# A change to a kernel

A Trainium2 kernel in raw Bass. Each change is traced through the code before it is run; then its result is given, and at the end why.

## The inputs

From the reference program:

~~~python
D_MODEL = 1024
BATCH = 1
SEQ = 512
DEPTH = 1
LRU_WIDTH = 512
LRU_BLOCKS = 8
LRU_BD = LRU_WIDTH // LRU_BLOCKS
LRU_C = 8.0
CONV_W = 4
DIFF_HEADS = 4
DIFF_HD = 64
DIFF_QBLK = 128
SWA_HEADS = 8
SWA_KV_HEADS = 2
SWA_GROUP = SWA_HEADS // SWA_KV_HEADS
SWA_HD = 64
WINDOW = 128
SWA_BLK = WINDOW
N_BRANCHES = 3
BRANCH_WIDTH = 512
REL_BUCKETS = 32
REL_MAX_DIST = 128
N_ATTN_HEADS = DIFF_HEADS + SWA_HEADS
N_EXPERTS = 32
TOP_K = 4
D_FF = 1024
SWIGLU_LIMIT = 7.0
SWIGLU_ALPHA = 1.702
MOE_BLK = 128
NORM_EPS = 1e-6
NEG_INF = -1e30
IN_SPLITS = (LRU_WIDTH, LRU_WIDTH,
             DIFF_HEADS * 2 * DIFF_HD, DIFF_HEADS * 2 * DIFF_HD, DIFF_HEADS * 2 * DIFF_HD,
             SWA_HEADS * SWA_HD, SWA_KV_HEADS * SWA_HD, SWA_KV_HEADS * SWA_HD,
             N_BRANCHES * D_MODEL)
IN_WIDTH = sum(IN_SPLITS)
DN_HEADS = 8
DN_HEAD_DIM = 64
DN_WIDTH = DN_HEADS * DN_HEAD_DIM
DN_CONV = 3
DN_CHUNK = 64
ATT_GROUPS = ((128, 1), (512, 4), (2048, 16))
N_GROUPS = 3
def setup_inputs(seed=0):
    out = dict(first_inputs(seed))
    for name, value in second_inputs(seed + 1).items():
        if name != "x":
            out[name + "_2"] = value
    return out
def setup_inputs(seed=0):
    import zlib
    import numpy as np
    out = dict(_drawn_inputs(seed))
    spreads = {}
    factors = {'norm_mix': 5.698,
     'norm_ffn': 2.866,
     'conv_b': 3.281,
     'lru_ba': 8.0,
     'lru_bx': 8.0,
     'diff_qnorm': 8.0,
     'diff_knorm': 8.0,
     'diff_lambda': 4.247,
     'diff_subln': 38.121,
     'swa_qnorm': 8.0,
     'swa_knorm': 8.0,
     'swa_sinks': 200.0,
     'b_router': 14.574,
     'b1': 8.0,
     'b2': 42.304,
     'dn_out_norm_w_2': 21.092,
     'attn_q_norm_w_2': 23.759,
     'attn_k_norm_w_2': 22.407,
     'norm2_w_2': 6.488}
    for name, (base, spread) in spreads.items():
        noise = np.random.default_rng([zlib.crc32(name.encode()), seed]).standard_normal(out[name].shape)
        drawn = base * np.exp(spread * noise) if base else spread * noise
        out[name] = jnp.asarray(drawn.astype(out[name].dtype))
    for name, factor in factors.items():
        out[name] = (out[name] * factor).astype(out[name].dtype)
    return out
~~~

## The kernel

This version passes the check below. Parts that the changes do not touch are left out, as marked.

~~~python
from contextlib import ExitStack, contextmanager
import math
import numpy as np
import concourse.bass as bass
from concourse import mybir
F32 = mybir.dt.float32
U32 = mybir.dt.uint32
I32 = mybir.dt.int32
F32R = mybir.dt.float32r
ACT = mybir.ActivationFunctionType
ALU = mybir.AluOpType
AX = mybir.AxisListType
P = 128
T = 512
TT = T // P
D = 1024
DK = D // P
# ... lines 18 to 21 left out
HD = 64
# ... lines 23 to 25 left out
FFC = 2816 // P
# ... lines 27 to 51 left out
    half = slice(0, HD)
# ... lines 53 to 121 left out
    a = np.asarray(a)[0]
    out = np.zeros((P, BC, P), np.float32)
    for h in range(8):
        r = HD * (h % 2)
        out[r:r + HD, h // 2, r:r + HD] = a[h]
    return out.reshape(P, -1)
def twin(nc, stack, name, shape):
# ... lines 129 to 136 stand in the diff
    def __init__(self, nc, ctx):
        self.nc = nc
        self.buf, self.part = twin(nc, ctx, "weight_ring", [P, 12, UNIT_F])
        self.loaded = [ctx.enter_context(nc.semaphore(f"weights_loaded{s}")) for s in range(8)]
        self.used = ctx.enter_context(nc.semaphore("weights_used"))
        self.rounded = ctx.enter_context(nc.semaphore("weights_rounded"))
        self.split = ctx.enter_context(nc.semaphore("weights_split"))
# ... lines 144 to 172 left out
    def load(self, sp, n):
        for _ in range(n):
# ... lines 175 to 179 left out
            if t - self.base >= self.slots:
                sp.wait_ge(self.used, t - self.base - self.slots + 1)
# ... lines 182 to 192 left out
    def ahead(self, who, eng, upto):
        end = len(self.units) if self.limit is None else self.limit
        while self.done[who] <= upto and self.done[who] < end:
# ... lines 196 to 199 left out
            if who == "act":
                eng.wait_ge(self.loaded[self.slot(t)], self.landed(t))
                if t - self.base >= self.slots // 2:
                    eng.wait_ge(self.used, t - self.base - self.slots // 2 + 1)
# ... lines 204 to 214 left out
def cols_of(w, k, c0, n=P):
    return w[0][:, k, c0:c0 + n], w[1][:, k, c0:c0 + n]
def build(nc, a, out):
    ctx = ExitStack()
    with ctx:
        dma_ok = ctx.enter_context(nc.allow_non_contiguous_dma(reason="weight tiles are strided"))
        ring = WeightRing(nc, ctx)
        def sb(stack, name, shape, dt=F32):
            return stack.enter_context(nc.sbuf_tensor(name, shape, dt))
# ... lines 224 to 229 left out
        ps = ctx.enter_context(nc.psum_tensor("ps", [P, 8, 512], F32))
# ... lines 231 to 258 left out
        for half in range(2):
# ... lines 260 to 264 left out
        ring.add_pair(wide(w_in, 2560), DK, 512, by_rows=False)
# ... lines 266 to 296 left out
        for j in range(FFC):
            ring.add([up[:, :, g, P * j:P * j + P] for g in range(2)], DK, 2 * P)
        for j in range(FFC // 2):
# ... lines 300 to 304 left out
        def reset_ring():
            nums = [s.num for s in ring.loaded + [ring.used, ring.rounded, ring.split]]
# ... lines 307 to 313 left out
        with stage("small_loaded", "x_loaded", "cond_rounded", "cond_ready", "row_ready", "row_copied", "picked", "gate_ready", "gate_copied", "mod_added") as (
# ... lines 315 to 352 left out
            def _(pe):
# ... lines 354 to 371 left out
                for g in range(3):
                    for c in range(DK):
# ... lines 374 to 380 left out
                        last.then_inc(ring.used if c < DK - 1 else row_ready, 1)
                        if c == DK - 1:
                            pe.wait_ge(row_ready, g + 1)
                            nc.tensor.nop().then_inc(ring.used, 1)
# ... lines 385 to 405 left out
        ring.slots = 4
        ring.restart(mix_at)
        def norm_stage(hT, scale, shift, hi=None, lo=None, preload=0):
            with stage("root_ready", "rows_ready", "turned", "turn_copied", "rounded") as (
# ... lines 410 to 415 left out
                def _(act):
# ... lines 417 to 423 left out
                    for k in range(DK):
                        act.wait_ge(turned, k + 1)
                        nc.scalar.activation(hT[:, k, :], ps[:, k % 4, :], ACT.Identity, scale=scale(k),
                                             bias=shift(k) if shift else 0.0).then_inc(turn_copied, 1)
                        if hi is not None:
                            act.wait_ge(turn_copied, k + 1)
                            nc.scalar.activation(hi[:, k, :], hT[:, k, :], ACT.Copy).then_inc(rounded, 1)
                @block.vector
                def _(dve):
# ... lines 433 to 440 left out
                    if hi is not None:
                        for k in range(DK):
                            dve.wait_ge(rounded, k + 1)
                            nc.vector.tensor_tensor(lo[:, k, :], hT[:, k, :], hi[:, k, :], ALU.subtract)
# ... lines 445 to 457 left out
        hT = (hT_hi, hT_lo)
        norm_stage(hT_full, lambda k: mod_cols[:, 8 + k:9 + k], lambda k: mod_cols[:, k:k + 1], *hT, preload=ring.slots)
        def project(hT, tiles, act_scratch):
            groups = [(ti, g) for ti, gs in enumerate(tiles) for g in gs]
            norms = [n for n, (_, g) in enumerate(groups) if g[0] == "norm"]
            unit_of, units = [], 0
            for gs in tiles:
                token = gs[0][0] == "token"
                unit_of += [units + (1 if token else gi // 2) for gi in range(len(gs))]
                units += 2 if token else (len(gs) + 1) // 2
            first_unit = ring.taken
            with stage("group_ready", "squared", "summed", "rooted", "bank_free0", "bank_free1", "bank_free2",
# ... lines 470 to 476 left out
                def _(pe):
# ... lines 478 to 484 left out
                    for gs in tiles:
                        if gs[0][0] == "token":
# ... lines 487 to 489 left out
                            for half in range(2):
                                w = ring.take(pe)
                                for t, g in enumerate(gs):
                                    if n + t >= 4 and half == 0:
                                        freed(pe, n + t - 4)
                                    for k in range(4):
                                        c = 4 * half + k
                                        last = product(nc, ps[:, (n + t) % 4, :], (g[1](hT[0], c), g[1](hT[1], c)), cols_of(w, k, 0, 512),
# ... lines 498 to 500 left out
                                if half == 0:
                                    last.then_inc(ring.used, 1)
                            n += 4
                            pe.wait_ge(group_ready, n)
                            nc.tensor.nop().then_inc(ring.used, 1)
                            continue
                        for gi, g in enumerate(gs):
                            if gi % 2 == 0:
                                w = ring.take(pe)
                            if n >= 4:
# ... lines 511 to 523 stand in the diff
                        sum_heads(m)
                @block.scalar
                def _(act):
                    def root(m):
                        act.wait_ge(summed, m + 1)
                        if m >= 2:
                            freed(act, norms[m - 2])
                        g = groups[norms[m]][1]
# ... lines 532 to 580 left out
        with stage("lru_loaded", "lam_exp", "lam_abs", "lam_ln", "group_ready", "raw_ready", "conv_ready", "gates_ready", "gates_done", "decay_ready",
# ... lines 582 to 589 left out
                sp.wait_ge(lru_loaded, 32)
            @block.tensor
            def _(pe):
                w = None
                def prod(n):
                    nonlocal w
                    if n % 2 == 0:
                        w = ring.take(pe)
# ... lines 598 to 606 stand in the diff
                    if c == 0:
                        pe.wait_ge(lru_loaded, 32)
                    pe.wait_ge(conv_ready, c + 1)
                    if c >= 2:
                        pe.wait_ge(gates_done, 2 * c - 2)
                    at = 4 + 2 * (c % 2)
                    nc.tensor.matmul(ps[:, at, :], lru_w[:, 0, c, :], xc[:, c, :], start=True, stop=True)
                    nc.tensor.matmul(ps[:, at + 1, :], lru_w[:, 1, c, :], xc[:, c, :], start=True, stop=True).then_inc(gates_ready, 1)
                for n in range(8):
                    prod(n)
# ... lines 617 to 693 left out
        def attention(units, stats, s_buf, p_turned):
# ... lines 695 to 701 left out
            with stage("scores_ready", "scores_read", "maxima_ready", "exps_ready", "probs_ready", "turned", "turned_read",
# ... lines 703 to 737 left out
                def _(act):
                    for i in range(N + 2):
# ... lines 740 to 745 left out
                        if i < N:
# ... lines 747 to 749 left out
                            if u.get("sinks") is not None:
# ... lines 751 to 758 left out
                def _(dve):
# ... lines 760 to 768 left out
                    for i in range(N + 3):
                        if i < N:
# ... lines 771 to 779 left out
                            if u.get("sinks") is None:
# ... lines 781 to 790 left out
                        if 1 <= i <= N:
# ... lines 792 to 797 left out
                            if u.get("sinks") is not None:
# ... lines 799 to 804 left out
                            if u.get("lam") is None:
# ... lines 806 to 815 left out
        def lay_out(elements, batches, units, subs=(), after=(), room_after=None, out_after=None, gate_after=None, lse=False):
            jobs, N = {}, len(units)
            def job(name, engine, length, rank, *needs):
                jobs[name] = (engine, length, rank, [x for x in needs if x is not None])
            steps_of = [BC if x["kind"] == "branch" else DK for x in elements]
            last = lambda e: ("prod", e, steps_of[e] - 1)
            by_kind = lambda kind: [e for e, x in enumerate(elements) if x["kind"] == kind]
            vs, gates, branches = by_kind("v"), by_kind("gate"), by_kind("branch")
            batch_of = {e: b for b, batch in enumerate(batches) for e in batch["elements"]}
# ... lines 825 to 831 stand in the diff
                for k in range(steps_of[e]):
                    before = (("prod", e, k - 1) if k else last(e - 1) if e else None)
                    job(("prod", e, k), "pe", 0.72, 9, before, *([("out", e - 2) if e >= 2 else None, ("split", x["unit"]),
                        ("source_split", x["source"]) if x["kind"] == "branch" else None] if k == 0 else []))
                needs = [last(e), ("out", e - 1) if e else None]
                if e in batch_of:
                    b = batch_of[e]
                    job(("square", e), "act", 0.7, 1, last(e), ("out", e - 1) if e else None, ("sums", b - 1) if b else None,
                        *([("spread", b - 1, len(batches[b - 1]["keys"]) - 1)] if b and batches[b - 1]["keys"] else []))
                    needs.append(("square", e))
                if x["kind"] == "v":
                    n = vs.index(e)
                    needs.append(("turn_v", vs[n - 2]) if n >= 2 else None)
                    job(("turn_v", e), "pe", 0.5, 2, ("out", e), ("v_copy", vs[n - 1]) if n else None)
                    job(("v_copy", e), "act", 0.7, 1, ("turn_v", e), ("weigh", x["values_of"]) if x.get("values_of") is not None else None)
                if x.get("scores_of") is not None:
# ... lines 848 to 851 left out
                if x["kind"] == "gate":
                    i = gates.index(e)
                    needs += [("gate", gates[i - 2]) if i >= 2 else None, gate_after if i == 0 else None]
                    job(("gate", e), "dve", 0.8 if x["source"] == 0 else 1.6, 2, ("out", e), ("out", branches[i]), ("gate", gates[i - 1]) if i else None,
                        out_after if i == 0 else None)
                job(("out", e), "act", 0.7, 1, *needs)
            last_unit = {u["batch"]: i for i, u in enumerate(units)}
            for b, batch in enumerate(batches):
                job(("sums", b), "pe", 1.8, 2, *[("square", e) for e in batch["elements"]], ("sums", b - 1) if b else None)
                job(("root", b), "act", 2.0, 0, ("sums", b), ("factors", b - 2) if b >= 2 else None)
                job(("factors", b), "dve", 0.5 + 0.6 * len(batch["keys"]), 0, ("root", b), ("evict", last_unit[b - 2]) if b >= 2 else None,
                    ("spread", b - 2, len(batches[b - 2]["keys"]) - 1) if b >= 2 and batches[b - 2]["keys"] else None)
                for j, e in enumerate(batch["keys"]):
                    job(("spread", b, j), "pe", 0.5, 1, ("factors", b), ("scale", b, j - 1) if j else None)
                    job(("scale", b, j), "dve", 0.85, 0, ("spread", b, j), ("out", e))
            keys = [("scale", b, j) for b, batch in enumerate(batches) for j in range(len(batch["keys"]))]
            for i, u in enumerate(units):
# ... lines 869 to 871 left out
                job(("score", i), "pe", 0.2 + 0.55 * wide, 2, *[("out", e) for e in u["needs"]], keys[u["keys"] - 1], ("factors", u["batch"]), one)
                job(("evict", i), "dve", 0.3 + 0.1 * len(u["scores"]) + 1.3 * wide + (0.8 if u.get("sinks") is not None else 0), 1, ("score", i),
                    ("turn", i - 3) if i >= 3 else None, one)
                job(("exp", i), "act", 0.2 + 0.3 * n + 0.55 * wide, 1, ("evict", i), ("exp", i - 1) if i else None)
                job(("norm", i), "dve", 0.5 + 0.65 * wide, 0, ("exp", i), ("norm", i - 1) if i else None)
                m = len(u["turns"])
                job(("turn", i), "pe", 0.12 * m + 0.1, 1, ("norm", i), ("p_copy", i - 1) if i else None, ("turn", i - 1) if i else None)
                job(("p_copy", i), "act", 0.2 + 0.12 * m, 0, ("turn", i), ("weigh", i - 1) if i else None)
                job(("weigh", i), "pe", 0.12 * m + 0.1, 0, ("p_copy", i), ("read", i - 1) if i else None, ("v_copy", vs[u["v"] - 1]))
                job(("read", i), "dve", 0.45, 0, ("weigh", i), ("read", i - 1) if i else None)
            for h, i in enumerate(subs):
                job(("sub_square", h), "act", 0.7, 2, ("read", i), ("sub_out", h - 1) if h else None)
                job(("sub_sums", h), "pe", 0.5, 2, ("sub_square", h), ("sub_mul", h - 1) if h else None)
                job(("sub_root", h), "act", 2.0, 0, ("sub_sums", h))
                job(("sub_wide", h), "dve", 1.0, 0, ("sub_root", h))
                job(("sub_out", h), "pe", 0.5, 1, ("sub_wide", h))
                job(("sub_mul", h), "dve", 0.85, 0, ("sub_out", h))
            for n, needs in enumerate(after):
                job(("source", n), "act", 2.0, 2, ("source", n - 1) if n else None, *needs)
                job(("source_split", n), "dve", 2.4, 2, ("source", n))
            if lse:
                job(("logs",), "act", 2.0, 0, ("norm", N - 1))
                job(("lse",), "dve", 1.0, 0, ("logs",))
                job(("lse_turn",), "pe", 1.6, 0, ("lse",), ("read", N - 1))
                job(("lse_copy",), "act", 2.2, 0, ("lse_turn",))
                job(("lse_sub",), "dve", 3.8, 0, ("lse_copy",))
                job(("lse_exp",), "act", 2.0, 0, ("lse_sub",))
                job(("weights",), "dve", 7.5, 0, ("lse_exp",))
                for n in range(3 * BC):
                    job(("w_spread", n), "pe", 0.9, 1, ("weights",), ("w_mul", n - 4) if n >= 4 else None, ("w_spread", n - 1) if n else None)
                    job(("w_mul", n), "dve", 0.85, 0, ("w_spread", n), ("w_mul", n - 1) if n else None)
                job(("w_sum",), "dve", 5.0, 0, ("w_mul", 3 * BC - 1))
# ... lines 904 to 916 left out
            while any(ready.values()):
                best = None
                for engine, names in ready.items():
                    for name, at in names.items():
                        if name[0] in spare_users and holder is not None:
# ... lines 922 to 926 left out
                        if best is None or key < best[0]:
# ... lines 928 to 941 left out
        def stream(hT, elements, batches, units, order, sq, factors, v_turn, stats, s_buf, p_turned, sub=None, merge=None, side=None, lse_of=None):
# ... lines 943 to 964 left out
            with stage("group_ready", "bank_free0", "bank_free1", "squared", "summed", "rooted", "factors_ready", "spread_ready",
# ... lines 966 to 983 left out
                def _(sp):
                    if lse_of is not None:
                        sp.dma_start(lse_of["selector"], a["selector"].rearrange("h (c n) -> h c n", c=BC)).then_inc(selector_loaded, 16)
                    if side is not None:
                        for n in range(2):
                            sp.dma_start(*side[n]["copy"]).then_inc(side_loaded[n % 2], 16)
                    for step in order["pe"]:
                        if step[0] == "prod" and elements[step[1]]["ends"] and step[2] == (BC if elements[step[1]]["kind"] == "branch" else DK) - 1:
                            ring.load(sp, 1)
                        if step[0] == "score" and side is not None:
# ... lines 994 to 997 left out
                    if lse_of is not None:
                        sp.wait_ge(selector_loaded, 16)
                @block.tensor
                def _(pe):
# ... lines 1002 to 1007 left out
                    def prod(e, k):
                        x = elements[e]
                        if x["unit"] not in w:
                            w[x["unit"]] = ring.take(pe)
                        steps = BC if x["kind"] == "branch" else DK
                        if k == 0 and e >= 2:
                            copied(pe, e - 2)
                        if k == 0 and x["kind"] == "branch":
# ... lines 1016 to 1025 stand in the diff
                        x = elements[e]
                        copied(pe, e)
                        take_spare(v_copied, v_at[e] + 1)
                        for t in range(TT):
                            last = nc.tensor.transpose(ps[:, 2, P * t:P * t + P], v_turn[:, v_at[e] % 2, x["tokens"](t)], ident)
                        last.then_inc(v_turned, 1)
                    def sums(b):
                        pe.wait_ge(squared, squared_at[batches[b]["elements"][-1]])
# ... lines 1034 to 1103 left out
                    for kind, *n in order["pe"]:
                        if kind == "prod":
                            prod(*n)
# ... lines 1107 to 1127 left out
                def _(act):
# ... lines 1129 to 1136 left out
                    def out(e):
# ... lines 1138 to 1140 left out
                        if x.get("scores_of") is not None:
# ... lines 1142 to 1164 left out
                    def turn_v(e):
                        x = elements[e]
                        act.wait_ge(v_turned, v_at[e] + 1)
                        if x.get("values_of") is not None:
# ... lines 1169 to 1192 left out
                    def exponentials(i):
# ... lines 1194 to 1196 left out
                        if u.get("sinks") is not None:
# ... lines 1198 to 1224 left out
                    for kind, *n in order["act"]:
                        if kind == "round":
# ... lines 1227 to 1252 left out
                def _(dve):
# ... lines 1254 to 1287 left out
                    def score(i):
# ... lines 1289 to 1293 left out
                        if u.get("side") is not None:
# ... lines 1295 to 1304 left out
                        if u.get("sinks") is None:
# ... lines 1306 to 1315 left out
                    def norm(i):
# ... lines 1317 to 1322 left out
                        if u.get("sinks") is not None:
# ... lines 1324 to 1329 left out
                        if u.get("lam") is None:
# ... lines 1331 to 1395 left out
                    if sub is not None:
# ... lines 1397 to 1428 left out
        def merge_elements(elements, sources):
            unit = max([e["unit"] for e in elements], default=-1) + 1
            first = []
            for n in range(sources):
                first.append(len(elements))
                for half in range(2):
                    elements += [dict(kind="branch", unit=unit, part=m, ends=int(m == 3), source=n) for m in range(4)]
                    elements += [dict(kind="gate", unit=unit + 1 + m // 2, part=m % 2, ends=m % 2, source=n, row=4 * half + m) for m in range(4)]
                    unit += 3
            return first
# ... lines 1439 to 1456 left out
        with stage("bias_loaded", "lam_sums", "lam_exps", "rows_ready", "rows_summed", "rows_stored", "shifted", "flipped",
# ... lines 1458 to 1499 left out
            def _(dve):
# ... lines 1501 to 1504 left out
                prod = work[:, 3072:3072 + 2 * HD].rearrange("p (a b) -> p a b", a=2)
                nc.vector.tensor_tensor(prod[:, 0, :], lv[0], lv[1], ALU.mult)
                nc.vector.tensor_tensor(prod[:, 1, :], lv[2], lv[3], ALU.mult)
                dve.drain()
                nc.vector.tensor_reduce(small[:, 36:38], prod, AX.X, ALU.add).then_inc(lam_sums, 1)
# ... lines 1510 to 1525 left out
        elements = []
        for pair in range(2):
            for n, (kind, buf) in enumerate((("v", dv), ("q", dqT), ("k", dkT))):
                for part in range(2):
                    h = 2 * pair + part
                    elements.append(dict(kind=kind, unit=3 * pair + n, part=part, ends=part, gain=gains[:, 0:1], tokens=natural,
                                         dst=(buf[:, :, P * h:P * h + P] if kind == "v" else buf[:, h, :])))
        batches = [dict(elements=[6 * pair + n for n in range(2, 6)], keys=[6 * pair + 4, 6 * pair + 5]) for pair in range(2)]
        elements += [dict(kind="k", unit=6, part=g, ends=g, dst=skT[:, g, :], gain=gains[:, 1:2], tokens=natural) for g in range(2)]
        elements.append(dict(kind="v", unit=7, part=0, ends=1, dst=sv, tokens=natural))
        elements += [dict(kind="q", unit=8 + m // 2, part=m % 2, ends=m % 2, dst=sqT[:, m, :], tokens=natural) for m in range(BC)]
# ... lines 1537 to 1569 left out
        stream(hT, elements, batches, units, order, scratch4, factors, v_turn, stats, s_buf, p_turned,
# ... lines 1571 to 1575 left out
        def merge_branches(hT, sources, mergedT, sig, gated):
            NB = len(sources)
            first_unit = ring.taken
            with stage("source_rounded", "source_ready", "gate_ready", "branch_ready", "sig_ready", "merged") as (
# ... lines 1580 to 1584 left out
                def _(pe):
                    for p in range(2 * NB):
                        w = ring.take(pe)
                        pe.wait_ge(source_ready, p // 2 + 1)
                        for m in range(4):
                            if p:
                                pe.wait_ge(merged, 4 * (p - 1) + m + 1)
                            for k in range(BC):
                                _, hi, lo = sources[p // 2]
                                last = product(nc, ps[:, 4 + m, :], cols_of(w, k, P * m), (hi[:, k, :], lo[:, k, :]), k == 0, k == BC - 1)
                            last.then_inc(branch_ready, 1)
                        pe.wait_ge(branch_ready, 4 * p + 4)
                        nc.tensor.nop().then_inc(ring.used, 1)
                        for m in range(4):
# ... lines 1599 to 1602 left out
                            for k in range(DK):
                                last = product(nc, ps[:, m, :], cols_of(w, k, P * (m % 2)), (hT[0][:, k, :], hT[1][:, k, :]), k == 0, k == DK - 1)
                            last.then_inc(gate_ready, 1)
                            if m % 2 == 1:
                                pe.wait_ge(gate_ready, 4 * p + m + 1)
                                nc.tensor.nop().then_inc(ring.used, 1)
# ... lines 1609 to 1646 left out
        def project_out(srcT, gate, load_x=None):
            full, hi, lo = srcT
            first_unit = ring.taken
            with stage("rounded", "split", "out_ready", "x_loaded") as (block, rounded, split, out_ready, x_loaded):
                @block.sync
                def _(sp):
                    if load_x is not None:
# ... lines 1654 to 1656 left out
                def _(pe):
                    for j in range(2):
                        for half in range(2):
                            w = ring.take(pe)
                            for t in range(TT):
                                for k in range(4):
                                    c = 4 * half + k
# ... lines 1664 to 1676 stand in the diff
                        nc.scalar.activation(hi[:, k, :], full[:, k, :], ACT.Copy).then_inc(rounded, 1)
                    ring.ahead("act", act, first_unit + 4)
                @block.vector
                def _(dve):
                    for k in range(DK):
                        dve.wait_ge(rounded, k + 1)
                        nc.vector.tensor_tensor(lo[:, k, :], full[:, k, :], hi[:, k, :], ALU.subtract).then_inc(split, 1)
                    for j in range(2):
                        ring.ahead("dve", dve, first_unit + 2 * j + 2)
                        for t in range(TT):
                            x = x_tok[:, t, 512 * j:512 * j + 512]
                            dve.wait_ge(out_ready, 4 * j + t + 1)
                            src = ps[:, 4 * j + t, :]
                            if gate is not None:
# ... lines 1691 to 1693 left out
                            if load_x is not None and j == 0 and t == 0:
# ... lines 1695 to 1763 left out
                        nc.tensor.matmul(ps[:, 1, E * t:E * t + E], K["before"] if s == t else ones, chosen[:, s, :],
                                         start=(s == 0), stop=(s == t))
# ... lines 1766 to 1857 left out
        def experts_pass(rounds, prefetched):
# ... lines 1859 to 1861 left out
            class Turn:
                def __init__(self, r, k, e, s):
                    self.first, self.last = s == 0, s == 12 * E - 4
                    self.more = s < 12 * (E - 1) - 4
                    self.e = e
                    self.i = e if r is None else r * E + e
                    self.q0 = k * 24 if r is None else r * HALVES + k * 24
# ... lines 1869 to 1871 left out
                    self.nth = same if r is None else r * (E // 2) + same
                    self.nth_after = self.nth + 1 if self.parity else self.nth
                    self.block = 0 if r is None else r + 1
# ... lines 1875 to 1907 left out
            with stage("hot_ready", "table_ready", "table_read", "x_turned", "xg_rounded", "xg_ready", "up_read",
# ... lines 1909 to 1916 left out
                def _(sp):
# ... lines 1918 to 1920 left out
                    def load_tile(t, o, src, dims):
                        q, slot, _, _ = t.half(o)
                        if not (t.first and prefetched):
                            sp.wait_ge(ring.used, q + (free0 - 6))
                        room = ring.buf[:, 2 * slot:2 * slot + 2, :].rearrange("p s n -> p (s n)").rearrange("p (a b) -> p a b", a=dims[0])
                        sp.dma_start(room, src).then_inc(ring.loaded[slot], 16)
                    def prologue(t):
                        if rounds:
                            sp.wait_ge(ring.used, t.q0 + free0)
                        load_b1(0)
                        if prefetched:
                            for o in (0, 2):
                                sp.nop().then_inc(ring.loaded[t.half(o)[1]], 16)
                    def turn(t):
                        o = 0
                        if not t.last:
                            for src, dims in up_tiles(t.e):
                                if not (t.first and prefetched and o < 4):
                                    load_tile(t, o, src, dims)
                                o += 2
                        if not t.first:
# ... lines 1942 to 1944 left out
                        if t.more:
                            sp.wait_ge(ring.used, t.half(0)[0] + (1 + free0))
# ... lines 1947 to 1950 left out
                def _(pool):
# ... lines 1952 to 1959 left out
                    def one_round(r):
# ... lines 1961 to 1963 left out
                        def freed(e):
                            pool.wait_ge(y_stored[e % 2], 8 * E * r + 16 * (e // 2 + 1) + before)
                            pool.nop().then_inc(y_free, 1)
# ... lines 1967 to 1973 left out
                    with when_needed(pool):
                        pool.nop().then_inc(x_turned, 2)
                        pool.nop().then_inc(y_free, 2)
# ... lines 1977 to 1979 left out
                def _(pe):
# ... lines 1981 to 1985 left out
                    def up(t):
# ... lines 1987 to 1991 left out
                        for k in range(DK):
# ... lines 1993 to 1996 left out
                            for n in range(4):
                                f = slice(512 * n, 512 * n + 512)
                                last = product(nc, ps[:, n, :], (x_hi, x_lo), (w_hi[:, f], w_lo[:, f]), False, k == DK - 1)
                            last.then_inc(ring.used, 1)
                    def down(t):
                        pe.wait_ge(y_read, t.i)
                        for m in range(4):
# ... lines 2004 to 2007 left out
                            for k in range(2):
                                x_hi, x_lo = (x[:, 2 * m + k, :] for x in (hid_hi, hid_lo))
                                for n in range(2):
                                    f = slice(512 * n, 512 * n + 512)
                                    last = product(nc, ps[:, 6 + n, :], (x_hi, x_lo), (w_hi[:, k, f], w_lo[:, k, f]),
                                                   m == 0 and k == 0, m == 3 and k == 1)
                            last.then_inc(ring.used, 1)
# ... lines 2015 to 2022 left out
                    def turn(t):
                        if not t.last:
                            up(t)
                        if not t.first:
# ... lines 2027 to 2029 left out
                        if not t.first:
# ... lines 2031 to 2038 left out
                    with when_needed(pe):
                        if not prefetched:
                            nc.tensor.nop().then_inc(ring.used, 8)
                        each_turn(pe, prologue, turn)
                @block.scalar
                def _(act):
                    def round_half(t, o, waits=True):
                        h = t.half(o)
                        act.wait_ge(ring.loaded[h[1]], t.landed(o))
                        if waits:
                            act.wait_ge(ring.used, h[0] + (free0 - 3))
# ... lines 2050 to 2058 left out
                    def read_out(t):
                        buf = 1 - t.parity
                        act.wait_ge(y_free, t.i)
                        act.wait_ge(ring.used, t.half(3 if t.last else 11)[0] + (1 + free0))
# ... lines 2063 to 2068 left out
                    def turn(t):
                        if not t.first:
# ... lines 2071 to 2074 left out
                        if not t.last:
# ... lines 2076 to 2085 left out
                            if not t.first:
                                for o in range(12, 16):
                                    round_half(t, o)
                        if not t.first:
                            read_out(t)
                    with when_needed(act):
# ... lines 2092 to 2094 left out
                        act.nop().then_inc(y_read, 1)
                        each_turn(act, prologue, turn)
                @block.vector
                def _(dve):
# ... lines 2099 to 2130 left out
                    def turn(t):
                        if not t.first:
# ... lines 2133 to 2137 left out
                        if not t.last:
# ... lines 2139 to 2142 left out
                            dve.wait_ge(ring.used, t.half(7)[0] + (1 + free0))
# ... lines 2144 to 2160 left out
                            if not t.first:
# ... lines 2162 to 2172 left out
        ring.limit = None
# ... lines 2174 to 2208 left out
        h1T_full, h1T_lo = in_ring(ring.buf), in_ring(ring.part)
        h1T_hi = sb(ctx, "h1T_hi", [P, DK, T], F32R)
        h1T = (h1T_hi, h1T_lo)
# ... lines 2212 to 2242 left out
        with stage("x_stored", "ab_loaded", "w_ab_rounded", "w_ab_ready", "abT_ready", "abT_read", "ab_ready", "ab_biased", "ab_exp", "g_ready", "cum_ready",
# ... lines 2244 to 2258 left out
            def _(pe):
# ... lines 2260 to 2277 left out
                for k in range(DK):
                    last = product(nc, ps[0:32, 6, :], (w_ab_hi[:, k, :], w_ab_lo[:, k, :]), (h1T_hi[:, k, :], h1T_lo[:, k, :]),
                                   k == 0, k == DK - 1)
                last.then_inc(abT_ready, 1)
                for n in range(12):
                    if n % 2 == 0:
                        w = ring.take(pe)
# ... lines 2285 to 2293 stand in the diff
                        pe.wait_ge(abT_read, 1)
                        for t in range(TT):
                            last = nc.tensor.transpose(ps[:, 5, 32 * t:32 * t + 32], abT[:, P * t:P * t + P], ident[0:32, 0:32])
                        last.then_inc(ab_ready, 1)
                    if n == 2:
                        pe.wait_ge(g_ready, 1)
                        for d, cum in ((0, "cum_f"), (1, "cum_b")):
# ... lines 2301 to 2762 left out
        elements, batches, units, side = [], [], [], []
        for g in range(3):
# ... lines 2765 to 2770 left out
            for pair in range(2):
                for n, (kind, buf) in enumerate((("v", v_room), ("q", qT), ("k", kT))):
                    for part in range(2):
                        c = 2 * pair + part
                        elements.append(dict(kind=kind, unit=6 * g + 3 * pair + n, part=part, ends=part, gain=key_gain[:, :],
# ... lines 2776 to 2780 left out
            for c in range(BC):
                n = 4 * g + c
                here = alibi_at[:, n % 2, :, 0:width]
                side.append(dict(copy=(here, a[f"alibi{g}"].rearrange("p (h x) -> p h x", h=8)[:, 2 * c:2 * c + 2, :]), first=len(units)))
# ... lines 2785 to 2805 left out
        for n in range(2, 12):
            side[n].update(at=side[n - 1]["first"], free=side[n - 1]["first"] - 1)
# ... lines 2808 to 2816 left out
        project_out((chan(xn_flat, 0, DK), h1T_hi, as_chunks(xn_part[:, :, :])), None, load_x=x_mid)
# ... lines 2818 to 2820 left out
        actT, actT_lo = twin(nc, ffn, "ffn_hidden", [P, FFC, T])
# ... lines 2822 to 2824 left out
        with stage("pads_ready", "up_ready", "raw_ready", "convolved", "gates_ready", "hidden_ready") as (
                block, pads_ready, up_ready, raw_ready, convolved, gates_ready, hidden_ready):
            @block.sync
            def _(sp):
                ring.load(sp, FFC)
            @block.tensor
            def _(pe):
                for j in range(FFC):
                    w = ring.take(pe)
                    for m in range(2):
                        n = 2 * j + m
# ... lines 2836 to 2845 stand in the diff
                    act.wait_ge(convolved, 2 * j + 1)
                    nc.scalar.activation(conv2[:, j % 4, 0, :], conv2[:, j % 4, 0, :], ACT.Silu).then_inc(gates_ready, 1)
                act.wait_ge(pads_ready, 1)
                for j in range(FFC):
                    ring.ahead("act", act, first_up + j + 1)
                    for m in range(2):
                        n = 2 * j + m
                        act.wait_ge(up_ready, n + 1)
# ... lines 2854 to 2858 left out
                silu(FFC - 1)
            @block.vector
            def _(dve):
# ... lines 2862 to 2867 left out
                for j in range(FFC):
                    ring.ahead("dve", dve, first_up + j + 1)
                    for m in range(2):
                        f = j + FFC * m
# ... lines 2872 to 2881 left out
                hidden(FFC - 1)
        first_down = ring.taken
        ND = FFC // 2
        hid_hi2 = arena_part[:, 0:4 * 2 * T].rearrange("p (b k t) -> p b k t", b=4, k=2)
        with stage("hid_rounded", "hid_split", "down_ready", "rows_ready", "stored") as (
                block, hid_rounded, hid_split, down_ready, rows_ready, stored):
            @block.tensor
            def _(pe):
                for j in range(ND):
                    w = ring.take(pe)
                    pe.wait_ge(hid_split, j + 1)
                    for t in range(TT):
                        for h in range(2):
                            for k in range(2):
                                tok = slice(P * t, P * t + P)
                                last = product(nc, ps[:, 2 * t + h, :], (hid_hi2[:, j % 4, k, tok], actT_lo[:, 2 * j + k, tok]),
                                               cols_of(w, k, 512 * h, 512), j == 0 and k == 0, j == ND - 1 and k == 1)
                        if j == ND - 1:
                            last.then_inc(down_ready, 1)
                    if j < ND - 1:
                        last.then_inc(ring.used, 1)
            @block.scalar
            def _(act):
                for j in range(ND):
                    if j >= 4:
                        act.wait_ge(ring.used, first_down - ring.base + j - 3)
# ... lines 2908 to 2961 left out
~~~

## The check

Each version is built for the chip and then run in the instruction-level simulator with its race detector on. The run must end, and the outputs must be finite and agree with the reference within bounds. A version can fail by a data race, a semaphore race, a deadlock, NaN or inf, wrong values, a read of memory that it has not written, or a refusal by the build. The simulator fills memory that was never written with NaN and refuses most reads of bytes that still belong to an earlier tile.

## Change 1, to the kernel above

~~~diff
--- before.py
+++ after.py
@@ -129,8 +129,10 @@
     at = -(-nc.sbuf_base // 32) * 32
     full = stack.enter_context(nc.sbuf_tensor(name, shape, F32))
     return full, nc.alloc_sbuf_tensor_at(name + "_part", shape, F32R, offset=at)
-def product(nc, out, x, y, start, stop):
-    nc.tensor.matmul(out, x[0], y[0], start=start, stop=False)
+def product(nc, out, x, y, start, stop, gives=None):
+    first = nc.tensor.matmul(out, x[0], y[0], start=start, stop=False)
+    if gives is not None:
+        first.then_inc(gives, 1)
     nc.tensor.matmul(out, x[1], y[0], start=False, stop=False)
     return nc.tensor.matmul(out, x[0], y[1], start=False, stop=stop)
 class WeightRing:
@@ -511,13 +513,13 @@
                                 freed(pe, n - 4)
                             for k in range(DK):
                                 last = product(nc, ps[:, n % 4, :], cols_of(w, k, P * (gi % 2)), (hT[0][:, k, :], hT[1][:, k, :]),
-                                               k == 0, k == DK - 1)
+                                               k == 0, k == DK - 1, ring.used if gi and gi % 2 == 0 and k == 0 else None)
                             last.then_inc(group_ready, 1)
                             n += 1
                             if n >= 2 and groups[n - 2][1][0] == "norm":
                                 sum_heads(m)
                                 m += 1
-                            if gi % 2 == 1 or gi == len(gs) - 1:
+                            if gi == len(gs) - 1:
                                 pe.wait_ge(group_ready, n)
                                 nc.tensor.nop().then_inc(ring.used, 1)
                     if groups[-1][1][0] == "norm":
@@ -598,9 +600,10 @@
                     if n >= 4:
                         pe.wait_ge(raw_ready, n - 3)
                     for k in range(DK):
-                        last = product(nc, ps[:, n % 4, :], cols_of(w, k, P * (n % 2)), (hT[0][:, k, :], hT[1][:, k, :]), k == 0, k == DK - 1)
+                        last = product(nc, ps[:, n % 4, :], cols_of(w, k, P * (n % 2)), (hT[0][:, k, :], hT[1][:, k, :]), k == 0, k == DK - 1,
+                                       ring.used if n in (2, 4, 6) and k == 0 else None)
                     last.then_inc(group_ready, 1)
-                    if n % 2 == 1:
+                    if n == 7:
                         pe.wait_ge(group_ready, n + 1)
                         nc.tensor.nop().then_inc(ring.used, 1)
                 def gates(c):
@@ -825,7 +828,7 @@
             n_units = max(x["unit"] for x in elements) + 1
             last_in = {x["unit"]: e for e, x in enumerate(elements)}
             for u in range(n_units + 1):
-                job(("round", u), "act", 2.0, 3, ("round", u - 1) if u else None, last(last_in[u - 2]) if u >= 2 else None)
+                job(("round", u), "act", 2.0, 3, ("round", u - 1) if u else None, ("prod", last_in[u - 2] + 1, 0) if u >= 2 else None)
                 job(("split", u), "dve", 2.4, 3, ("round", u), ("split", u - 1) if u else None)
             spare = []
             for e, x in enumerate(elements):
@@ -1016,10 +1019,10 @@
                             pe.wait_ge(source_ready, x["source"] + 1)
                         rhs = merge["sources"][x["source"]][1:] if x["kind"] == "branch" else hT
                         last = product(nc, ps[:, e % 2, :], cols_of(w[x["unit"]], k, P * x["part"]), [h[:, k, :] for h in rhs],
-                                       k == 0, k == steps - 1)
+                                       k == 0, k == steps - 1, ring.used if k == 0 and e and elements[e - 1]["ends"] else None)
                         if k == steps - 1:
                             last.then_inc(group_ready, 1)
-                            if x["ends"]:
+                            if e == len(elements) - 1:
                                 pe.wait_ge(group_ready, e + 1)
                                 nc.tensor.nop().then_inc(ring.used, 1)
                     def turn_v(e):
@@ -1664,13 +1667,13 @@
                                     if t == 0 and j == 0:
                                         pe.wait_ge(split, c + 1)
                                     last = product(nc, ps[:, 4 * j + t, :], cols_of((hi, lo), c, P * t), cols_of(w, k, 0, 512),
-                                                   c == 0, c == DK - 1)
+                                                   c == 0, c == DK - 1, ring.used if j == 1 and half == t == k == 0 else None)
                                 if half == 1:
                                     last.then_inc(out_ready, 1)
                             if half == 0:
                                 last.then_inc(ring.used, 1)
-                        pe.wait_ge(out_ready, 4 * j + 4)
-                        nc.tensor.nop().then_inc(ring.used, 1)
+                    pe.wait_ge(out_ready, 2 * TT)
+                    nc.tensor.nop().then_inc(ring.used, 1)
                 @block.scalar
                 def _(act):
                     for k in range(DK):
@@ -2285,9 +2288,10 @@
                     if n >= 4:
                         pe.wait_ge(convolved, n - 3)
                     for k in range(DK):
-                        last = product(nc, ps[:, n % 4, :], cols_of(w, k, P * (n % 2)), (h1T_hi[:, k, :], h1T_lo[:, k, :]), k == 0, k == DK - 1)
+                        last = product(nc, ps[:, n % 4, :], cols_of(w, k, P * (n % 2)), (h1T_hi[:, k, :], h1T_lo[:, k, :]), k == 0, k == DK - 1,
+                                       ring.used if n and n % 2 == 0 and k == 0 else None)
                     last.then_inc(group_ready, 1)
-                    if n % 2 == 1:
+                    if n == 11:
                         pe.wait_ge(group_ready, n + 1)
                         nc.tensor.nop().then_inc(ring.used, 1)
                     if n == 0:
@@ -2836,10 +2840,11 @@
                         if n >= 8:
                             pe.wait_ge(raw_ready, n - 7)
                         for k in range(DK):
-                            last = product(nc, ps[:, n % 8, :], cols_of(w, k, P * m), (h1T_hi[:, k, :], h1T_lo[:, k, :]), k == 0, k == DK - 1)
+                            last = product(nc, ps[:, n % 8, :], cols_of(w, k, P * m), (h1T_hi[:, k, :], h1T_lo[:, k, :]), k == 0, k == DK - 1,
+                                           ring.used if j and m == k == 0 else None)
                         last.then_inc(up_ready, 1)
-                    pe.wait_ge(up_ready, 2 * j + 2)
-                    nc.tensor.nop().then_inc(ring.used, 1)
+                pe.wait_ge(up_ready, 2 * FFC)
+                nc.tensor.nop().then_inc(ring.used, 1)
             @block.scalar
             def _(act):
                 def silu(j):
~~~

### Trace

1. Hunks in order.
 - `product` gains `gives`; its first matmul then increments that semaphore.
 - `project`: `ring.used` moves to the first matmul of the next unit (`gi` even and nonzero, `k == 0`); the nop remains only at `gi == len(gs) - 1`.
 - LRU stage: increments at n = 2, 4, 6; nop at n == 7.
 - `lay_out`: `("round", u)` now needs `("prod", last_in[u - 2] + 1, 0)`.
 - `stream`: increment at `k == 0` when `elements[e - 1]["ends"]`; nop only at the last element.
 - `project_out`: increment at j = 1, half = t = k = 0; one wait and nop after both j.
 - Delta-net projections: increments at n = 2, 4, ..., 10; nop at n == 11.
 - FFN up: increment at `j and m == k == 0`; one nop after the loop.
 No shape, bank or buffer changes. The time of the `ring.used` increments moves, and with it what `("round", u)` needs in `lay_out`.

2. `product`. Are two increments put on one instruction? `gives` rides the `start=start` matmul; `group_ready`, `out_ready` and the half-0 `ring.used` ride the returned third matmul. These are distinct instructions. Calls without `gives` get `None` and behave as before.

3. Does completion of unit u+1's first matmul prove that unit u is no longer read? The Trainium skill's TensorE page states that MATMULs start and complete in program order, and only LDWEIGHTS is pulled ahead. Every weight load of unit u precedes its own matmul, which completes before the signalling one. Neither the signalling matmul nor its load reads unit u's slot. A writer released by this increment therefore meets no reader of u.

4. Count in `project`. Four groups: units 0 and 1; increment at gi = 2, nop after gi = 3, so 2 for 2 units. Five groups: gi = 2, gi = 4, then the nop at gi = 4, so 3 for (5+1)//2 = 3. One group: nop only. Token tiles keep their own two increments.

5. Other counts. LRU: 3 + 1 = 4 units over 8 groups. Delta net: 5 + 1 = 6 over 12. FFN up: FFC - 1 = 21, plus 1, is 22. `project_out`: half 0 twice, j = 1 first matmul, final nop, so 4. The final wait there, `out_ready >= 2 * TT = 8`, equals 4 per j on two passes. The nop sits at the indentation of `for j`, hence after the loop.

6. `stream` count. Every element with `ends` except the last is followed by exactly one increment at the next element's k = 0. The last needs `ends = 1`: `sqT` m = 3 gives 1, a merge gate m = 3 gives 1, a k with part 1 gives 1. Totals match.

7. Can a nop's increment overtake a matmul's? A nop runs on the sequencer, so dispatch alone proves nothing. In the changed loops each remaining nop stands behind a wait on the last product's semaphore, and the earlier increments of its stage ride earlier matmuls. The values of `ring.used` thus arrive in one order, so a wait for a given value is met by one increment.

8. Does delayed release create a cycle through rounding? With `ring.slots = 4`, act rounds unit t only when `used >= t - base - 1`, that is, unit t-2 is released. That now needs unit t-1's first matmul, which needs t-1 split. Rounding t-1 needs t-3 released, signalled at t-2. The chain descends. The last unit of a stage is released by its nop, so a following stage's rounding never waits for a matmul of its own stage beyond this pattern.

9. FFN up, by hand. At act j = 5, `ring.ahead(..., first_up + 6)` needs unit 4 released, by the first matmul of n = 10. That needs `raw_ready >= 3` and unit 5 split. Act has already passed j = 4, so raw values through n = 9 exist; unit 5 was rounded at act j = 4, and dve splits it at its own j = 4 before its conv work. At j = 0, unit 1 waits for the previous stage's last release. At j = 21 the next unit needs unit 20 released, by n = 42's first matmul.

10. `project_out`. Act rounds through first + 4. Unit +2 needs unit +0 (last of half 0). Unit +3 needs +1, released by j = 1's first matmul, which takes unit +2; dve split that at j = 0 through `first_unit + 2 * j + 2`. Banks 4 to 7 have no wait. Unit +4 needs +2, released in half 0 of j = 1. Closed.

11. Delta net and LRU. The increment at n needs the bank: `convolved >= n - 3`, or `raw_ready >= n - 3`. At n = 4 that is group 0 only, one group later than the old release needed. In the delta net the `g_ready` wait follows prod(2), while unit 0's release is prod(2)'s first matmul, so it precedes the wait. The LRU placement of `gates(c)` between products, and of act's `ahead` calls there and in `project`, is left out.

12. `lay_out`. Does the new key exist? u reaches n_units, so `last_in[n_units - 2] + 1` is at most the last element: it exists. `("prod", e+1, 0)` needs split of unit u-1 and `out` e-1, neither of which needs round u. The graph is acyclic and act's order respects the later release.

13. SP in `stream` is not in that graph. After the last step of an ending element it executes `ring.load(sp, 1)`, which, with four slots filled ahead, waits for that unit's release, now at the next product. Side loads at `score` steps queue behind it. For group 1, product 22 waits for `out` 20, probably behind group 0's third-chunk scores. `side[n].at = side[n - 1]["first"]`, a whole chunk before use, gives slack: one way to hang is for PE to reach a step dependent on the unissued side copy, such as a `turn`, before product 22. A turn comes after evict, exp and norm, while product 22 needs only one `out` after the scores. The dependence lines for `scores_of` are left out, so this is unproved but unlikely.

14. Branch elements wait for a source split that may follow attention; SP may stall there, but only side copies would suffer. Whether that stream passes `side` is not printed; `side` is built after the second-layer elements, where no merge elements are shown.

15. Weighing: counts balance, reads are ordered, and rounding chains descend. The riskiest new link is SP's load held until the next product, with side copies behind it; the one-chunk lead in `side[n].update(at=side[n - 1]["first"], ...)` most likely covers it. The forecast is a pass, with a deadlock as the alternative.

Verdict before the run: it passes the check (chance of passing: 76 in 100).

### Result

The version passed the check.

## Why change 1 passed

A near version deadlocked:

~~~text
DeadlockException: Deadlock detected!
simulate(): machine quiescent with 13 timeline(s) still parked — deadlock:
  Core 0: ACT waits for PE, PE waits for ACT.
  The program has branches, so an instruction said to be still to come may never run.
  Core 0: ACT is stuck at I-3495 (Activation, kernel.py:206): weights_used (Sem108) is 10 and must be >= 11. PE I-1857 (Matmult, kernel.py:133) would add 1, but comes 15 instructions after I-1839, where PE is stuck; 196 more instructions would add to it.
[cut]
~~~

From that version to this one:

~~~diff
--- before.py
+++ after.py
@@ -829,5 +829,5 @@
             last_in = {x["unit"]: e for e, x in enumerate(elements)}
             for u in range(n_units + 1):
-                job(("round", u), "act", 2.0, 3, ("round", u - 1) if u else None, last(last_in[u - 2]) if u >= 2 else None)
+                job(("round", u), "act", 2.0, 3, ("round", u - 1) if u else None, ("prod", last_in[u - 2] + 1, 0) if u >= 2 else None)
                 job(("split", u), "dve", 2.4, 3, ("round", u), ("split", u - 1) if u else None)
             spare = []
~~~

The riskiest place is `stream`. A unit's release no longer follows its own last product. It rides the next element's first matmul through `gives`. That matmul stands behind `copied(pe, e - 2)`, PE's wait for an `out` job of ACT, and behind whatever else PE's order puts before it. ACT's `round` of unit u waits in `ring.ahead` for the release of unit u-2. So in ACT's order `("out", last_in[u - 2] - 1)` must come before `("round", u)`. The line that secures this is `("prod", last_in[u - 2] + 1, 0) if u >= 2 else None`: in `lay_out` that product already needs `("out", e - 2)` and the split of unit u-1.

The near version kept `last(last_in[u - 2])`, so the order could place the round before that `out`, or before another ACT job that PE awaits ahead of the releasing product. Its run shows ACT stuck on `weights_used` at 10, needing 11. The increment belongs to PE Matmult I-1857, 15 instructions after I-1839, where PE is stuck. The message says ACT and PE wait on each other; PE's exact wait is cut. In `prod` only a few waits stand between `copied` and the first matmul, so the distance of 15 instructions suggests a wait in a job that PE's order puts before that product. The old dependence was sufficient while the release followed the old unit's own last product. The rule comes from the code: in ACT's order a `round` must come after every ACT job that PE awaits before the instruction that really increments, and naming that instruction's job in the scheduling graph secures this here.

On a chip. No chip run of this version is shown, and a pass in the simulator leaves that open.

The trace in hindsight. The forecast was right. Step 12 decided it: the product now named needs `out` e-1 and the split of unit u-1, and ACT's order follows the later release. Step 8 alone would not close the near fault, since its chain names only splits and omits PE's waits for other ACT jobs, such as `copied`; the edge checked in step 12 orders the round after the releasing product and so after those jobs. Step 15 ranks SP's load with the side copies as riskiest, whereas the near run broke at the round order. Steps 13 and 14 rested on left-out lines and a guess; the passing run settles that no hang arises there in the simulator. Step 11 left the LRU and `project` placements open, and the pass settles the LRU ones likewise.

To carry over. When a release moves onto a later instruction and a separate graph orders the engines' queues, check that the graph's edge names that instruction, with the waits standing before it.
